# A change to a kernel

A Trainium2 kernel in raw Bass. Each change is traced through the code before it is run; then its result is given, and at the end why.

## The inputs

From the reference program:

~~~python
D_MODEL = 1024
BATCH = 1
SEQ = 512
DEPTH = 1
HEAD_DIM = 64
A_GROUPS = ((128, 1), (512, 4), (2048, 16))
A_HEADS = 4
B_Q_HEADS = 8
B_KV_HEADS = 2
B_GROUP = B_Q_HEADS // B_KV_HEADS
B_WINDOW = 128
C_HEADS = 4
X_HEADS = 4
MEM_LEN = 256
D_FF = -(-8 * D_MODEL // (3 * 256)) * 256
NUM_BUCKETS = 32
MAX_DISTANCE = 2048
BLOCK = 128
N_A_BIAS = len(A_GROUPS) * A_HEADS
N_BIAS_HEADS = N_A_BIAS + B_Q_HEADS
FGATE_BIAS = 3.0
NEG_INF = -1e30
LN_EPS = 1e-5
ALPHA = (2 * DEPTH) ** 0.25
BETA = (8 * DEPTH) ** -0.25
IN_SPLITS = (
    len(A_GROUPS) * A_HEADS * HEAD_DIM,
    len(A_GROUPS) * A_HEADS * HEAD_DIM,
    len(A_GROUPS) * A_HEADS * HEAD_DIM,
    B_Q_HEADS * HEAD_DIM,
    B_KV_HEADS * HEAD_DIM,
    B_KV_HEADS * HEAD_DIM,
    C_HEADS * HEAD_DIM,
    C_HEADS * HEAD_DIM,
    C_HEADS * HEAD_DIM,
    C_HEADS,
    3 * D_MODEL,
)
IN_WIDTH = sum(IN_SPLITS)
SPLIT_POINTS = [int(p) for p in np.cumsum(IN_SPLITS)[:-1]]
~~~

The reference program's inputs, by name, type and shape:

~~~text
x: float32 [1, 512, 1024]
mem: float32 [1, 256, 1024]
w_in: float32 [1, 1024, 6916]
b_in: float32 [1, 6916]
attn_sinks: float32 [1, 8]
w_branch_a: float32 [1, 256, 1024]
w_branch_b: float32 [1, 512, 1024]
w_branch_c: float32 [1, 256, 1024]
w_mix_out: float32 [1, 1024, 1024]
ln1_g: float32 [1, 1024]
ln1_b: float32 [1, 1024]
w_xq: float32 [1, 1024, 256]
w_xkv: float32 [1, 1024, 512]
w_xo: float32 [1, 256, 1024]
ln2_g: float32 [1, 1024]
ln2_b: float32 [1, 1024]
w_ffn_in: float32 [1, 1024, 5632]
w_ffn_out: float32 [1, 2816, 1024]
ln3_g: float32 [1, 1024]
ln3_b: float32 [1, 1024]
rel_bias: float32 [32, 20]
~~~

## The kernel

This version passes the check below. Parts that the changes do not touch are left out, as marked.

~~~python
from contextlib import ExitStack
import numpy as np
import concourse.bass as bass
from concourse import mybir
from concourse.alu_op_type import AluOpType as ALU
F32 = mybir.dt.float32
F32R = mybir.dt.float32r
BF16 = mybir.dt.bfloat16
ACT = mybir.ActivationFunctionType
P = 128
D = 1024
SEQ = 512
MEM = 256
DH = 64
KT = D // P
TT = SEQ // P
N_AH, N_G = 4, 3
N_BH, N_BKV, N_CH, N_XH = 8, 2, 4, 4
D_FF = 2816
# ... lines 20 to 29 left out
GATES = 3844
# ... lines 31 to 60 left out
T_QA, T_KA, T_KC, T_QB, T_N = 0, 6, 12, 16, 22
T_KB, T_QC, T_MASK, T_RECIP, T_WIDE = T_KA, T_KA + 2, T_KC + 2, T_QA + 2, T_QA + 4
# ... lines 63 to 67 left out
PVBC = 18
PQB = 22
PG = 31
PM = 63
# ... lines 72 to 74 left out
PXO = 77
PF = 79
PO = PF + 2 * (D_FF // P)
P_END = PO + D_FF // P
N_PAIR = D // 256
FF_T = D_FF // P
FF_PAIR = FF_T // 2
FRONT = ([("piece", 18), ("scores", 0), ("piece", 19), ("scores", 1), ("piece", 20), ("scores", 2), ("piece", 21),
          ("scores", 3), ("piece", 22), ("piece", 23), ("piece", 24), ("forward", 0), ("piece", 25), ("piece", 26),
# ... lines 84 to 94 stand in the diff
N_GROUP_PAIRS = 22
C_AT = [0, 128, 384, 768]
C_SCORES_AT = [10, 12, 14, 16]
# ... lines 98 to 108 left out
def make_jobs():
    jobs = []
    for h in range(N_AH):
        base, pair, part = 2048 * h, h - h % 2, h % 2
        even, odd = head_units(pair), head_units(pair + 1)
# ... lines 114 to 116 left out
        for at, kind, b0, first in ((1, "A1", 896, True), (3, "A2", 1408, False)):
# ... lines 118 to 131 left out
        pair, at = h - h % 2, [2048 * h + a for a in C_AT]
# ... lines 133 to 156 left out
    order, split = [], PVBC
# ... lines 158 to 167 left out
        first = 2 * j - 7 if j < 8 else C_SCORES_AT[j - 8]
# ... lines 169 to 171 left out
def build_layer(nc, A, out):
    JOBS = make_jobs() + make_cross_jobs()
# ... lines 174 to 196 left out
    for n, (j, g) in enumerate(group_list):
        kind, h, first, last = JOBS[j][1][g][2:]
        key = (j, "A12" if kind in ("A1", "A2") else kind, h)
# ... lines 200 to 222 left out
    w_f1 = A["w_ffn_in"][0].rearrange("(k p) n -> p k n", p=P)
# ... lines 224 to 227 left out
    with ExitStack() as ctx:
        def sem(name):
            return ctx.enter_context(nc.semaphore(name))
        def sb(name, shape, dt=F32, stack=None):
            return (stack or ctx).enter_context(nc.sbuf_tensor(name, shape, dt))
        sb("pad_base", [P, 96])
        raw = [sb(f"raw{i}", [P, 2048]) for i in range(2)]
        w_hi = [sb(f"w_hi{i}", [P, 1024], F32R) for i in range(2)]
        w_lo = [sb(f"w_lo{i}", [P, 1024], F32R) for i in range(2)]
# ... lines 237 to 242 stand in the diff
        sink = sb("sink", [P, N_BH])
        neg_sink = sb("neg_sink", [P, N_BH])
# ... lines 245 to 253 left out
        with ExitStack() as st:
# ... lines 255 to 266 left out
            cum3 = sb("cum3", [P, TT, 3, N_CH], F32, st)
            cparts = sb("cparts", [P, TT, N_CH, 3], BF16, st)
# ... lines 269 to 274 stand in the diff
        with ExitStack() as st:
            memt_hi = sb("memt_hi", [P, KT, MEM], F32R, st)
# ... lines 277 to 283 stand in the diff
            vbc = sb("vbc", [P, TT, VBC_N], F32, st)
            sb("pad_vbc", [P, LINE_PAD], F32, st)
# ... lines 286 to 291 left out
        with ExitStack() as st:
# ... lines 293 to 305 left out
            sb("hold_p", [P, 4 * 2048 - TT * D - 3 * SEG_N - P - N_BIAS - (SEG_N + 1) // 2 - 3 * N_BIAS - P // 2], F32, st)
# ... lines 307 to 309 left out
            moved = sb("moved", [P, TT * 2 * 24], F32, st)
            shift = sb("shift", [P, 896], BF16, st)
# ... lines 312 to 317 stand in the diff
                sg = sb("sg", [P, 6, 512], F32, st)
                mt = sb("mt", [P, 3, 512], F32, st)
            with ExitStack() as st:
# ... lines 321 to 323 left out
                with ExitStack() as st2:
# ... lines 325 to 338 left out
                xr = sb("xr", [P, SEQ], F32, st)
                xm = sb("xm", [P, SEQ], F32, st)
                sb("pad_c", [P, 2 * KT * SEQ + PAD_V - N_XH // 2 * MEM - 2 * N_XH * DH - 6 * 1024 - 3 * SEQ], F32, st)
                qx = sb("qx", [P, 2, SEQ], F32, st)
                probx = sb("probx", [P, 2, 2048], F32, st)
                ptx = sb("ptx", [P, PT_SLOTS, 512], F32, st)
                ox_hi = sb("ox_hi", [P, 2, SEQ], F32R, st)
# ... lines 346 to 352 stand in the diff
        first_hi, first_lo = sem("first_hi"), sem("first_lo")
        hi_done, lo_done, piece_done = sem("hi_done"), sem("lo_done"), sem("piece_done")
        x_in = {turn: sem(f"x_in{turn[0]}_{turn[1]}") for turn in X_TURNS}
        mem_in, small_in, resid_in = sem("mem_in"), sem("small_in"), sem("resid_in")
        table_src, one_hot_ready, rel_ready = sem("table_src"), sem("one_hot_ready"), sem("rel_ready")
        const_ready = sem("const_ready")
        turned, turn_hi, turn_lo = sem("turned"), sem("turn_hi"), sem("turn_lo")
        mem_turned, mem_hi, mem_lo = sem("mem_turned"), sem("mem_hi"), sem("mem_lo")
        seg_ps, seg_ready, seg_out, table_in = sem("seg_ps"), sem("seg_ready"), sem("seg_out"), sem("table_in")
# ... lines 362 to 373 left out
        abs_ready, act_f, lparts_ready, cum_ps, cum_ready, cumt_ps, cumt_out = (
            sem("abs_ready"), sem("act_f"), sem("lparts_ready"), sem("cum_ps"), sem("cum_ready"), sem("cumt_ps"), sem("cumt_out"))
        o_hi_done, o_lo_done = sem("o_hi_done"), sem("o_lo_done")
        o_ab_hi, o_ab_lo = sem("o_ab_hi"), sem("o_ab_lo")
        sig_done, merged_even, merged_odd = sem("sig_done"), sem("merged_even"), sem("merged_odd")
        merge_step, ffn_step = sem("merge_step"), sem("ffn_step")
        var_done = sem("var_done")
        half_norm = sem("half_norm")
        rows_done, y_done, mean_done, sq_done, rstd_done, norm_done, gb_in = (
            sem("rows_done"), sem("y_done"), sem("mean_done"), sem("sq_done"), sem("rstd_done"), sem("norm_done"), sem("gb_in"))
# ... lines 384 to 389 stand in the diff
                return 48 + h * TT + t
# ... lines 391 to 431 left out
        def split_slot(p):
            for first, n, hi, lo in ((PM + 2, 4, x_hi, x_lo), (PKX, 2, k_hi, k_lo), (PXQ, 2, c_hi, c_lo), (PXO + 1, 1, k_hi, k_lo)):
                if first <= p < first + n:
                    return hi[:, p - first, :], lo[:, p - first, :]
            if p == PXO:
# ... lines 437 to 446 stand in the diff
            if PM + 6 <= p < PM + 8:
                return p - 5
            if PKX <= p < PXQ:
                return PM
            if PXQ <= p < PVX or p == PXO:
                return PM + 8
            if PVX <= p < PXO:
                return p - 5
            if p == PXO + 1:
                return PKX + 1
            if PF <= p < PF + 2:
                return p - 3
            if PF + 2 <= p < PF + 4:
                return PXQ + 2
            if PO + FF_T - N_TAIL <= p < PO + FF_T - 2:
                return PO
            if PO + FF_T - 2 <= p:
                return p - 5
            return p - 1
        def raw_piece(p):
            hi, lo = split_slot(p)
            i, slot = piece_place(p)
# ... lines 469 to 482 left out
        def piece_place(p):
            c = chunk_of(p)
            first = 2 * c if p <= PQB + 4 else 2 * c - 1
# ... lines 486 to 488 left out
        def chunk_loads(c):
            r = raw[c % 2]
            k8 = r[:, :].rearrange("p (k c) -> p k c", k=KT)
# ... lines 492 to 497 left out
            if p < PVBC:
                n0 = 256 * (c - 3)
# ... lines 500 to 505 left out
            if c < 13:
                n0 = QB + 256 * (c - 11)
# ... lines 508 to 510 left out
            if c < 16:
                n0 = QC + 256 * (c - 14)
# ... lines 513 to 523 left out
        CG, CM, CF, CO = 16, 32, 40, 40 + 2 * FF_PAIR
        arrivals = [0, 0]
        arrive_at = {}
        for c in range(CO + FF_PAIR):
            n_dma = 6 // 2 if CG <= c < CM and (c - CG) % 4 == 3 else len(chunk_loads(c)) if c < CG or CM <= c < CF else 1
# ... lines 529 to 534 stand in the diff
            first_chunk = raw[0][:, :].rearrange("p (k c) -> p k c", k=KT)
            for n, (t, hf) in enumerate(X_TURNS):
                if t < 2:
                    cols = slice(512 * hf, 512 * hf + 512)
                    sp.dma_start(x_nat[:, t, cols], A["x"][0, t * P:(t + 1) * P, cols]).then_inc(x_in[t, hf], 16)
                elif hf == 0:
                    sp.dma_start(x_nat[:, t, :], A["x"][0, t * P:(t + 1) * P, :]).then_inc(x_in[t, hf], 16)
                if n == 0:
                    sp.dma_start(first_chunk[:, 0:4, :], chunk_loads(0)[0][1][:, 0:4, :]).then_inc(first_in, 16)
# ... lines 544 to 579 left out
            for i in range(N_PAIR):
                for q in range(4):
                    sp.wait_ge(lo_done, i * 8 + (PG + 2 * q - 2))
                    k8 = raw[q % 2][:, :].rearrange("p (k c) -> p k c", k=KT)
                    if q < 3:
                        n0 = GATES + q * D + i * 256
# ... lines 586 to 589 left out
            for c in range(CM, CF):
                load(c)
                if c == CM:
                    sp.wait_ge(o_ab_lo, N_OUT_AB)
                    sp.wait_ge(o_lo_done, KT - N_OUT_AB)
                    sp.dma_start(resid[:, :, :], A["x"][0].rearrange("(t p) n -> p t n", p=P)).then_inc(resid_in, 16)
                    for i, w in enumerate(("ln1_g", "ln1_b")):
                        sp.dma_start(gb[:, i, :], A[w][0:1, :].to_broadcast([P, D])).then_inc(gb_in, 16)
# ... lines 598 to 616 stand in the diff
            for c in range(2):
                sp.wait_ge(norm_done, 3 * TT + c)
                cols = slice(512 * c, 512 * c + 512)
                sp.dma_start(out[0, (TT - 1) * P:, cols], resid[:, TT - 1, cols]).then_inc(stored, 16)
            sp.wait_ge(stored, 16 * (TT + 1))
        @block.gpsimd
        def _(pool):
# ... lines 624 to 686 left out
            for m in range(N_OUT_AB):
# ... lines 688 to 693 left out
                pool.tensor_tensor(o_lo[:, m, :], qk[:, OUT_TILES[m], :], o_hi[:, m, :].bitcast(F32),
                                   ALU.subtract).then_inc(o_ab_lo, 1)
            def widen_cross(pair):
                c = stat_col("X", 2 * pair, 0)
                pool.wait_ge(rsum_ready, N_OUT - N_AH + pair + 1)
                if pair:
                    pool.wait_ge(recip_ps, N_OUT - N_AH + 1)
# ... lines 701 to 711 stand in the diff
        def _(act):
# ... lines 713 to 720 stand in the diff
                t, hf = n // 2, n % 2
                act.wait_ge(turned, count + 1)
                act.copy(xt_hi[:, 4 * hf:4 * hf + 4, t * P:(t + 1) * P],
                         ps[:, 2 * t + hf, :].rearrange("p (k c) -> p k c", k=4)).then_inc(turn_hi, 1)
            def first_split(q):
                act.wait_ge(first_in, 16)
                cols = slice(512 * q, 512 * q + 512)
                act.copy(w_hi[0][:, cols], raw[0][:, cols]).then_inc((first_hi, hi_done)[q], 1)
# ... lines 729 to 733 left out
            def exps(j, b):
                units = JOBS[j][0][b]
                first = bank_units_end[(j, b)] - len(units)
# ... lines 737 to 909 left out
            split(PF + 2)
            split(PF + 3)
            square(TT + 2)
# ... lines 913 to 942 stand in the diff
        @block.vector
        def _(dve):
# ... lines 945 to 948 left out
                dve.wait_ge(dve_step, chain[0])
# ... lines 950 to 956 stand in the diff
                t, hf = n // 2, n % 2
                dve.wait_ge(turn_hi, count + 1)
                at = (slice(None), slice(4 * hf, 4 * hf + 4), slice(t * P, (t + 1) * P))
                dve.tensor_tensor(xt_lo[at], ps[:, 2 * t + hf, :].rearrange("p (k c) -> p k c", k=4),
                                  f32(xt_hi[at]), ALU.subtract).then_inc(turn_lo, 1)
            def first_rest(q):
                dve.wait_ge((first_hi, hi_done)[q], 1)
# ... lines 964 to 1230 left out
            def gate_iteration(i, last):
                for q in range(8):
                    if 0 < q < 7:
                        gate_rest(i, q + 1, 0)
                    if q >= 6:
# ... lines 1236 to 1261 left out
                        dve.tensor_tensor(ml, mt[:, 0, :], f32(mh), ALU.subtract).then_inc(merge_step, 1)
            gate_iteration(0, False)
            with dve.Fori(1, N_PAIR - 1) as i:
                gate_iteration(i, False)
            gate_iteration(N_PAIR - 1, True)
            def norm_sums(n, halves=(0, 1)):
                t = n % TT
                if n == 0:
                    dve.wait_ge(resid_in, 16)
                for c in halves:
                    if (t, c) == (TT - 1, 1):
                        dve.wait_ge(piece_done, (PM + KT, PXO + 2, P_END)[n // TT])
                    else:
                        dve.wait_ge(rows_done, (2 * TT - 1) * (n // TT) + 2 * t + c + 1)
                    v = resid[:, t, c * 512:(c + 1) * 512]
                    dve.scalar_tensor_tensor(out=v, in0=v, scalar=ALPHA, in1=ps[:, 2 * t + c, :], op0=ALU.mult, op1=ALU.add,
                                             accum_out=row_sum[:, t, c:c + 1]).then_inc(y_done, 1)
# ... lines 1279 to 1281 left out
                dve.tensor_scalar(neg_mean[:, t:t + 1], row_sum[:, t, 0:1], row_sum[:, t, 1:2], -1.0 / D, ALU.add,
                                  ALU.mult).then_inc(mean_done, 1)
# ... lines 1284 to 1398 left out
            rest_of(PF + 3)
            norm_gamma(TT + 3)
# ... lines 1401 to 1439 stand in the diff
                if t < TT - 1:
                    norm_out(2 * TT + t)
# ... lines 1442 to 1445 left out
        def _(pe):
            def mm3(dst, a_hi, a_lo, b_hi, b_lo, start, stop):
                pe.matmul(dst, a_hi, b_hi, start=start, stop=False)
                pe.matmul(dst, a_lo, b_hi, start=False, stop=False)
                return pe.matmul(dst, a_hi, b_lo, start=False, stop=stop)
            def tile_piece(p, bank, a_hi=xt_hi, a_lo=xt_lo, cols=slice(0, SEQ), at=0, signal=True, ks=range(KT)):
                wh, wl = (w.rearrange("p (k c) -> p k c", k=KT) for w in split_slot(p))
# ... lines 1453 to 1463 left out
            def v_piece(p, k0, nk, cols, place, pick, x_hi=xt_hi, x_lo=xt_lo, tiles=TT):
                s = p % 2
                wh, wl = (w[s][:, 0:nk * cols].rearrange("p (k c) -> p k c", k=nk) for w in (w_hi, w_lo))
                for kk in range(nk):
                    k = k0 + kk
                    for t in range(tiles):
                        bank, c0, first, last = place(t)
# ... lines 1471 to 1725 left out
            def gate_iteration(i, first=False):
# ... lines 1727 to 1739 left out
                for b in range(2):
# ... lines 1741 to 1747 left out
                    wh, wl = (w[p % 2][:, :].rearrange("p (k c) -> p k c", k=KT) for w in (w_hi, w_lo))
# ... lines 1749 to 1755 left out
            def rows_part(p, k, t, n, a_hi, a_lo, start, stop):
                w_h, w_l = split_slot(p)
                cols = slice(n * 512, (n + 1) * 512)
                rows = slice(t * P, (t + 1) * P)
                return mm3(ps[:, 2 * t + n, :], a_hi[:, k, rows], a_lo[:, k, rows], w_h[:, cols], w_l[:, cols], start, stop)
            def rows_tail(p0, n_k, n_tail, t, a_hi, a_lo, ready=None, halves=(0, 1), part=slice(0, None)):
# ... lines 1762 to 1768 stand in the diff
                            ins = rows_part(p0 + k, k, t, n, a_hi, a_lo, k == 0, k == n_k - 1)
                            if k == n_k - 1:
# ... lines 1771 to 1884 left out
            def by_part(q, x, ks, at):
                c_h, c_l = (w.rearrange("p (k c) -> p k c", k=KT) for w in split_slot(PF + q))
                cols = slice(at, at + 256)
                dst = ps[:, q, cols]
# ... lines 1889 to 1905 left out
            for q in range(2, 4):
                pe.wait_ge(lo_done, PF + q + 1)
# ... lines 1908 to 1910 left out
            by_part(0, xt_hi, range(4), 256)
            pe.wait_ge(turn_hi, 4 * TT + 8)
            by_part(0, xt_hi, range(4, KT), 256)
            pe.wait_ge(turn_lo, 4 * TT + 8)
# ... lines 1915 to 1940 stand in the diff
            for t in range(TT):
                rows_tail(PO, FF_T, N_TAIL, t, h_hi, h_lo, lambda k: pe.wait_ge(h_done, k + 1))
def v_piece_two(pe, p, w_hi, w_lo, x_hi, x_lo, ps, k0, tiles, place, mm3, pick, part=range(4)):
    wh, wl = (w[p % 2][:, :].rearrange("p (k c) -> p k c", k=4) for w in (w_hi, w_lo))
    for kk in part:
        k = k0 + kk
        for t in tiles:
            bank, c0 = place(t)
            a_hi, a_lo = pick(x_hi, k, t), pick(x_lo, k, t)
            dst = ps[:, bank, c0:c0 + 256]
            first = k == 0 and c0 == 0
# ... lines 1952 to 1969 left out
~~~

## The check

Each version is built for the chip and then run in the instruction-level simulator with its race detector on. The run must end, and the outputs must be finite and agree with the reference within bounds. A version can fail by a data race, a semaphore race, a deadlock, NaN or inf, wrong values, a read of memory that it has not written, or a refusal by the build. The simulator fills memory that was never written with NaN and refuses most reads of bytes that still belong to an earlier tile.

## Change 1, to the kernel above

~~~diff
--- before.py
+++ after.py
@@ -84,11 +84,27 @@
           ("piece", 27), ("back", 0), ("piece", 28), ("piece", 29), ("turns", 0), ("piece", 30)])
 AMID_SCORES = 24
 GATE_AHEAD = 2
-MIX_ORDER = [2, 3, 0, 1]
+OUT_ORDER = [0, 2, 1, 3]
+N_BLOCK = 2 * (D_FF // P // 2 - 1)
 X_TURNS = [(0, 0), (1, 0), (0, 1), (1, 1), (2, 0), (2, 1), (3, 0), (3, 1)]
 X_BANK = (2, 3, 4, 5, 6, 7, 2, 3)
 BY_HALVES = (TT, TT + 1)
 N_TAIL = 6
+def products_in_order():
+    order = []
+    for n in range(N_BLOCK):
+        order.append(("P1", n))
+        if n:
+            order.append(("P4", n - 1))
+        order.append(("P5", n))
+        if n:
+            order.append(("P3", n - 1))
+        order += [("P6", n), ("P2", n), ("P7", n)]
+    return order + [("P4", N_BLOCK - 1), ("P3", N_BLOCK - 1)]
+PRODUCT = {key: m for m, key in enumerate(products_in_order())}
+LAST = N_BLOCK - 1
+def counted(p):
+    return p if p < PO else p - 2 * N_BLOCK
 def band_at(t):
     return 0 if t == 0 else P + (t - 1) * 256
 N_SELF = 12
@@ -237,6 +253,8 @@
         xt_hi = sb("xt_hi", [P, KT, SEQ], F32R)
         xt_lo = sb("xt_lo", [P, KT, SEQ], F32R)
         ident = sb("ident", [P, P])
+        with ExitStack() as st:
+            u_a = sb("u_a", [P, 512], F32, st)
         spread = sb("spread", [P, 516], BF16)
         upper = sb("upper", [P, 256], BF16)
         bias_t = sb("bias_t", [P, 54])
@@ -269,6 +287,8 @@
             gates_t = sb("gates_t", [P, SEQ], BF16, st)
             pick = sb("pick", [P, 2, N_CH // 2], BF16, st)
             sb("pad_line", [P, PAD_LINE], F32, st)
+        with ExitStack() as st:
+            s3_lo = sb("s3_lo", [P, D], F32R, st)
         norm_part = sb("norm_part", [P, D])
         zero = sb("zero", [P, 256])
         sb("hold_small", [P, HOLD_SMALL - 256])
@@ -277,7 +297,9 @@
             memt_lo = sb("memt_lo", [P, KT, MEM], F32R, st)
         sa = sb("sa", [P, 2, 512])
         ht = sb("ht", [P, 512])
-        sb("hold_mem", [P, 2 * KT * MEM - 3 * 512])
+        s1_hi = sb("s1_hi", [P, D], F32R)
+        s1_lo = sb("s1_lo", [P, D], F32R)
+        w_t1 = sb("w_t1", [P, 4, P])
         with ExitStack() as st:
             qk = sb("qk", [P, T_N, SEQ], F32, st)
             va = sb("va", [P, TT, 768], F32, st)
@@ -312,6 +334,10 @@
         PAD_V = TT * (768 + VBC_N) - KT * SEQ + LINE_PAD
         with ExitStack() as keep:
             resid = sb("resid", [P, TT, D], F32, keep)
+            with ExitStack() as st:
+                s2_hi = sb("s2_hi", [P, D], F32R, st)
+                s2_lo = sb("s2_lo", [P, D], F32R, st)
+                w_t2 = sb("w_t2", [P, 4, P], F32, st)
             gb = sb("gb", [P, 2, D], F32, keep)
             squares = sb("squares", [P, D], BF16, keep)
             with ExitStack() as st:
@@ -346,7 +372,11 @@
                 ox_lo = sb("ox_lo", [P, 2, SEQ], F32R, st)
             with ExitStack() as st:
                 h_hi = sb("h_hi", [P, FF_T, SEQ], F32R, st)
+                with ExitStack() as st2:
+                    sb("hold_h", [P, 6 * SEQ], F32, st2)
+                    sums = sb("sums", [P, 8, 4, 256], F32, st2)
                 h_lo = sb("h_lo", [P, FF_T, SEQ], F32R, st)
+                s3_hi = sb("s3_hi", [P, D], F32R, st)
         ps = ctx.enter_context(nc.psum_tensor("ps", [P, 8, 512], F32))
         raw_in = [sem(f"raw_in{i}") for i in range(2)]
         first_in = sem("first_in")
@@ -384,6 +414,16 @@
         memkv_out, xq_ps, xq_out, zero_ready = sem("memkv_out"), sem("xq_ps"), sem("xq_out"), sem("zero_ready")
         xm_done, ox_hi_done, oxl_done = sem("xm_done"), sem("ox_hi_done"), sem("oxl_done")
         silu_done, h_done = sem("silu_done"), sem("h_done")
+        half_in = [sem(f"half_in{i}") for i in range(2)]
+        left_sum, sum_done, sum3_done, sum_hi, sum_lo = (
+            sem("left_sum"), sem("sum_done"), sem("sum3_done"), sem("sum_hi"), sem("sum_lo"))
+        right_sum = sem("right_sum")
+        t1_done, t2_done, t3_done, t4_done = sem("t1_done"), sem("t2_done"), sem("t3_done"), sem("t4_done")
+        op_hi, op_lo, prod_done = sem("op_hi"), sem("op_lo"), sem("prod_done")
+        seed_done, u2_done, u3_done, c22_done, c12_done = (
+            sem("seed_done"), sem("u2_done"), sem("u3_done"), sem("c22_done"), sem("c12_done"))
+        silu0_done, silu1_done = sem("silu0_done"), sem("silu1_done")
+        m0_done, m1_done, hh_done = sem("m0_done"), sem("m1_done"), sem("hh_done")
         stored = sem("stored")
         def stat_col(kind, h, t):
             if kind == "X":
@@ -437,10 +477,55 @@
                 return c_hi[:, 2, :], c_lo[:, 2, :]
             if PF + 2 <= p < PF + 4:
                 return c_hi[:, PF + 3 - p, :], c_lo[:, PF + 3 - p, :]
+            if p == PO:
+                return s1_hi[:, :], s1_lo[:, :]
             if PO + FF_T - N_TAIL <= p < PO + FF_T - 2:
                 i = 2 * (p - (PO + FF_T - N_TAIL))
                 return (x[:, i:i + 2, :].rearrange("p k c -> p (k c)") for x in (xt_hi, xt_lo))
             return w_hi[p % 2][:, :], w_lo[p % 2][:, :]
+        def quarter(x):
+            return x[:, :].rearrange("p (k c) -> p k c", k=4)
+        def x_sum(j, part):
+            if j == 4:
+                return (xt_hi, xt_lo)[part][:, 0:4, 256:512]
+            return quarter(((s1_hi, s1_lo), (s2_hi, s2_lo), (s3_hi, s3_lo))[j - 1][part])
+        def left_operand(kind, part):
+            x = (xt_hi, xt_lo)[part]
+            if kind == "P1":
+                return x[:, 0:4, 0:256]
+            if kind == "P2":
+                return x[:, 4:8, 0:256]
+            if kind == "P4":
+                return x[:, 4:8, 256:512]
+            return x_sum({"P5": 1, "P6": 2, "P7": 3, "P3": 4}[kind], part)
+        F11, F12, F21, F22, SUM1, SUM2, SUM3, SUM4 = (sums[:, i, :, :] for i in range(8))
+        def w_quarter(n, row, col):
+            k8 = raw[n % 2][:, :].rearrange("p (k c) -> p k c", k=KT)
+            return k8[:, 4 * row:4 * row + 4, P * col:P * col + P]
+        def right_operand(kind, n):
+            if kind == "P1":
+                return w_quarter(n, 0, 0)
+            if kind == "P2":
+                return w_quarter(n, 1, 0)
+            if kind == "P3":
+                return w_quarter(n, 1, 1)
+            if kind == "P5":
+                return w_t1[:, :, :]
+            if kind == "P7":
+                return w_quarter(n, 0, 1)
+            return w_t2[:, :, :]
+        def op_slot(m, part):
+            w = (w_hi, w_lo)[part][m % 4 // 2]
+            return quarter(w[:, 512 * (m % 2):512 * (m % 2) + 512])
+        def bank_a(n):
+            return ps[:, 4 + 2 * (n % 2), 0:256]
+        def bank_b(n):
+            return ps[:, 5 + 2 * (n % 2), 0:256]
+        def bank_c(n):
+            return ps[:, 2 + n % 2, 256:512]
+        def held(n):
+            return u_a if n % 2 == 0 else ht
+        LO, HI = slice(0, 256), slice(256, 512)
         def slot_spent(p):
             if PM + 2 <= p < PM + 6:
                 return PM
@@ -529,6 +614,7 @@
             arrivals[c % 2] += 16 * n_dma
             arrive_at[c] = arrivals[c % 2]
         G_ARR = [32, 64]
+        F_IN = [arrive_at[CF - 2], arrive_at[CF - 1]]
         block = ctx.enter_context(nc.Block())
         @block.sync
         def _(sp):
@@ -598,19 +684,31 @@
             sp.wait_ge(norm_done, TT)
             for i, w in enumerate(("ln2_g", "ln2_b")):
                 sp.dma_start(gb[:, i, :], A[w][0:1, :].to_broadcast([P, D])).then_inc(gb_in, 16)
-            for i in range(FF_PAIR):
-                for q in range(2):
-                    sp.wait_ge(lo_done, i * 4 + (PF + 2 * q - 2))
-                    n0 = i * 256 + q * D_FF
-                    sp.dma_start(raw[q][:, :].rearrange("p (k c) -> p k c", k=KT),
-                                 w_f1[:, :, n0:n0 + 256]).then_inc(raw_in[q], 16)
-            sp.wait_ge(norm_done, 2 * TT)
-            for i, w in enumerate(("ln3_g", "ln3_b")):
-                sp.dma_start(gb[:, i, :], A[w][0:1, :].to_broadcast([P, D])).then_inc(gb_in, 16)
+            for q in range(2):
+                sp.wait_ge(lo_done, PF + 2 * q - 2)
+                sp.dma_start(raw[q][:, :].rearrange("p (k c) -> p k c", k=KT),
+                             w_f1[:, :, q * D_FF:q * D_FF + 256]).then_inc(raw_in[q], 16)
+            for n in range(N_BLOCK):
+                q = n % 2
+                if n < 2:
+                    sp.wait_ge(lo_done, PF + 2 * q + 2)
+                else:
+                    sp.wait_ge(op_lo, PRODUCT["P3", n - 2] + 1)
+                k8 = raw[q][:, :].rearrange("p (k c) -> p k c", k=KT)
+                n0 = (1 + n // 2) * 256 + q * D_FF
+                sp.dma_start(k8[:, 0:4, :], w_f1[:, 0:4, n0:n0 + 256]).then_inc(half_in[q], 16)
+                sp.dma_start(k8[:, 4:8, :], w_f1[:, 4:8, n0:n0 + 256]).then_inc(raw_in[q], 16)
             for n in range(FF_PAIR):
-                sp.wait_ge(lo_done, PO + 2 * n - 2)
+                if n < 2:
+                    sp.wait_ge(op_lo, PRODUCT["P3", LAST - 1 + n] + 1)
+                else:
+                    sp.wait_ge(lo_done, counted(PO + 2 * n - 2))
                 sp.dma_start(raw[n % 2][:, :].rearrange("p (k c) -> p k c", k=2),
                              w_f2[:, 2 * n:2 * n + 2, :]).then_inc(raw_in[n % 2], 16)
+                if n == 1:
+                    sp.wait_ge(prod_done, PRODUCT["P6", LAST] + 1)
+                    for i, w in enumerate(("ln3_g", "ln3_b")):
+                        sp.dma_start(gb[:, i, :], A[w][0:1, :].to_broadcast([P, D])).then_inc(gb_in, 16)
             for t in range(TT - 1):
                 sp.wait_ge(norm_done, 2 * TT + t + 1)
                 sp.dma_start(out[0, t * P:(t + 1) * P, :], resid[:, t, :]).then_inc(stored, 16)
@@ -701,11 +799,31 @@
                 by_head = rsum[:, c:c + 2 * TT].rearrange("p (h t) -> p t h", t=TT)
                 pool.tensor_copy(xw[:, :, :].rearrange("p t (h d) -> p t h d", h=2),
                                  by_head.unsqueeze(3).to_broadcast([P, TT, 2, DH])).then_inc(recip_wide, 1)
+            def left_sums():
+                pool.wait_ge(turn_lo, 4 * TT + 4)
+                pool.tensor_tensor(F11, xt_hi[:, 0:4, LO].bitcast(F32), xt_lo[:, 0:4, LO].bitcast(F32), ALU.add).then_inc(left_sum, 1)
+                pool.tensor_tensor(F12, xt_hi[:, 4:8, LO].bitcast(F32), xt_lo[:, 4:8, LO].bitcast(F32), ALU.add).then_inc(left_sum, 1)
+                pool.wait_ge(left_sum, 1)
+                pool.wait_ge(right_sum, 1)
+                pool.tensor_tensor(SUM3, F11, F21, ALU.subtract).then_inc(sum3_done, 1)
+            def weight_sums(n):
+                pool.wait_ge(half_in[n % 2], 16 * (1 + n // 2))
+                if n:
+                    pool.wait_ge(t2_done, n)
+                    pool.wait_ge(op_lo, PRODUCT["P5", n - 1] + 1)
+                pool.tensor_tensor(w_t1[:, :, :], w_quarter(n, 0, 1), w_quarter(n, 0, 0), ALU.subtract).then_inc(t1_done, 1)
+                pool.wait_ge(raw_in[n % 2], F_IN[n % 2] + 16 * (2 + n // 2))
+                pool.wait_ge(t1_done, n + 1)
+                pool.tensor_tensor(w_quarter(n, 0, 1), w_quarter(n, 1, 1), w_quarter(n, 0, 1), ALU.subtract).then_inc(t3_done, 1)
             for n in range(3 * TT):
                 t = n % TT
                 if n == TT:
                     widen_cross(0)
                     widen_cross(1)
+                if n == 2 * TT:
+                    left_sums()
+                    for b in range(N_BLOCK):
+                        weight_sums(b)
                 pool.wait_ge(var_done, n + 1)
                 pool.tensor_tensor(rstd[:, t:t + 1], var[:, t:t + 1], half[:, 0:1], ALU.pow).then_inc(rstd_done, 1)
         @block.scalar
@@ -713,8 +831,12 @@
             def split(p):
                 c = chunk_of(p)
                 act.wait_ge(raw_in[c % 2], arrive_at[c])
-                if p >= 2:
-                    act.wait_ge(piece_done, slot_spent(p))
+                if p == PO:
+                    act.wait_ge(prod_done, PRODUCT["P5", LAST] + 1)
+                elif PO < p < PO + 3 or PO + FF_T - N_TAIL <= p < PO + FF_T - 2:
+                    act.wait_ge(prod_done, PRODUCT["P7", LAST] + 1 if p == PO + 1 else len(PRODUCT))
+                elif p >= 2:
+                    act.wait_ge(piece_done, counted(slot_spent(p)) if p < PO else counted(slot_spent(p) + 2) - 2)
                 src, hi, _ = raw_piece(p)
                 act.copy(hi, src).then_inc(hi_done, 1)
             def turn_drain(n, count):
@@ -913,30 +1035,109 @@
             square(TT + 3)
             turn_tile(2, 2)
             turn_tile(2, 3)
-            F_BASE = [arrive_at[CF - 2], arrive_at[CF - 1]]
-            def ffn_split(i, q, wrap):
-                p = PF + q
-                slot = (q // 2) % 2
-                act.wait_ge(raw_in[slot], (i + wrap) * 16 + (F_BASE[slot] + 16))
-                act.wait_ge(piece_done, (i + wrap) * 4 + (p - 1))
-                v = raw[slot][:, :].rearrange("p (k c) -> p k c", k=KT)[:, :, (q % 2) * P:(q % 2 + 1) * P]
-                act.copy(w_hi[p % 2][:, :].rearrange("p (k c) -> p k c", k=KT), v).then_inc(hi_done, 1)
-            def ffn_iteration(i, first=False, last=False):
-                for q in range(4):
-                    if last and q == 3:
-                        split(PO)
-                    elif not (first and q < 3):
-                        ffn_split(i, (q + 1) % 4, (q + 1) // 4)
-                    if q < 2:
-                        act.wait_ge(piece_done, i * 4 + (PF + q + 1))
-                        if not first:
-                            act.wait_ge(h_done, i * 2)
-                        act.activation(sa[:, q, :], ps[:, q, :], ACT.Silu).then_inc(silu_done, 1)
-            ffn_iteration(0, first=True)
-            with act.Fori(1, FF_PAIR - 1) as i:
-                ffn_iteration(i)
-            ffn_iteration(FF_PAIR - 1, last=True)
-            for n in range(1, FF_T):
+            def first_silu(q):
+                act.wait_ge(piece_done, PF + q + 1)
+                act.activation(sa[:, q, :], ps[:, q, :], ACT.Silu).then_inc(silu_done, 1)
+            def sum_round(j):
+                if j == 3:
+                    act.wait_ge(sum3_done, 1)
+                else:
+                    act.wait_ge(sum_done, min(j, 3))
+                if j == 4:
+                    act.wait_ge(piece_done, PF + 4)
+                act.copy(x_sum(j, 0), (SUM1, SUM2, SUM3, SUM4)[j - 1]).then_inc(sum_hi, 1)
+            def op_round(kind, n):
+                if n > LAST:
+                    return
+                m = PRODUCT[kind, n]
+                if kind == "P1":
+                    act.wait_ge(half_in[n % 2], 16 * (1 + n // 2))
+                elif kind in ("P2", "P3"):
+                    act.wait_ge(raw_in[n % 2], F_IN[n % 2] + 16 * (2 + n // 2))
+                else:
+                    act.wait_ge({"P5": t1_done, "P6": t2_done, "P7": t3_done, "P4": t4_done}[kind], n + 1)
+                if m >= 4:
+                    act.wait_ge(prod_done, m - 3)
+                else:
+                    act.wait_ge(piece_done, PF + 2)
+                act.copy(op_slot(m, 0), right_operand(kind, n)).then_inc(op_hi, 1)
+            def seed(n):
+                act.wait_ge(prod_done, PRODUCT["P1", n] + 1)
+                if n < 2:
+                    act.wait_ge(h_done, n + 1)
+                elif n % 2:
+                    act.wait_ge(m0_done, 2 * (n // 2))
+                act.copy(bank_c(n), bank_a(n)).then_inc(seed_done, 1)
+            def hold_u2(n):
+                act.wait_ge(prod_done, PRODUCT["P6", n] + 1)
+                if n % 2:
+                    act.wait_ge(h_done, 2 * (n // 2) + 2)
+                act.copy(held(n)[:, LO], bank_c(n)).then_inc(u2_done, 1)
+            def hold_u3(n):
+                act.wait_ge(prod_done, PRODUCT["P7", n] + 1)
+                act.copy(held(n)[:, HI], bank_c(n)).then_inc(u3_done, 1)
+            def silu_left(n):
+                act.wait_ge(prod_done, PRODUCT["P2", n] + 1)
+                act.wait_ge(h_done, n + 1)
+                act.activation(sa[:, 0, LO], bank_a(n), ACT.Silu).then_inc(silu0_done, 1)
+            def silu_right(n):
+                act.wait_ge(prod_done, PRODUCT["P4", n] + 1)
+                act.activation(sa[:, 0, HI], bank_c(n), ACT.Silu).then_inc(silu0_done, 1)
+            def silu_second(n):
+                act.wait_ge(c22_done, n + 1)
+                act.wait_ge(c12_done, n + 1)
+                if n == 0:
+                    act.wait_ge(h_done, 2)
+                else:
+                    act.wait_ge(m1_done, n // 2)
+                act.activation(sa[:, 1, :], u_a[:, :], ACT.Silu).then_inc(silu1_done, 1)
+            def round_first(j):
+                act.wait_ge(m0_done, 2 * j + 2)
+                act.copy(h_hi[:, 2 * j + 2, :], sa[:, 0, :]).then_inc(hh_done, 1)
+            def round_second(j):
+                act.wait_ge(m1_done, j + 1)
+                act.copy(h_hi[:, 2 * j + 3, :], ht[:, :]).then_inc(hh_done, 1)
+            def ffn_block(n):
+                odd, j = n % 2, n // 2 - 1
+                if n:
+                    hold_u3(n - 1)
+                    op_round("P3", n - 1)
+                seed(n)
+                op_round("P6", n)
+                if odd:
+                    silu_right(n - 1)
+                op_round("P2", n)
+                op_round("P7", n)
+                if not odd and n:
+                    round_first(j)
+                hold_u2(n)
+                op_round("P1", n + 1)
+                if odd:
+                    silu_second(n - 1)
+                else:
+                    silu_left(n)
+                op_round("P4", n)
+                op_round("P5", n + 1)
+                if not odd and n:
+                    round_second(j)
+            first_silu(0)
+            sum_round(1)
+            first_silu(1)
+            sum_round(2)
+            op_round("P1", 0)
+            op_round("P5", 0)
+            sum_round(3)
+            for n in range(N_BLOCK):
+                ffn_block(n)
+                if n == 0:
+                    sum_round(4)
+            split(PO)
+            hold_u3(LAST)
+            op_round("P3", LAST)
+            split(PO + 1)
+            round_first(LAST // 2)
+            round_second(LAST // 2)
+            for n in range(2, FF_T):
                 split(PO + n)
             for t in range(TT):
                 square(2 * TT + t)
@@ -950,7 +1151,7 @@
             def f32(ap):
                 return ap.bitcast(F32)
             def rest_of(p):
-                dve.wait_ge(hi_done, p + 1)
+                dve.wait_ge(hi_done, counted(p) + 1)
                 src, hi, lo = raw_piece(p)
                 dve.tensor_tensor(lo, src, f32(hi), ALU.subtract).then_inc(lo_done, 1)
             def turn_drain(n, count):
@@ -1401,39 +1602,114 @@
             norm_end(TT + 3)
             turn_tile(2, 2)
             turn_tile(2, 3)
-            def ffn_rest(i, q, wrap):
-                p = PF + q
-                slot, s = (q // 2) % 2, p % 2
-                dve.wait_ge(hi_done, (i + wrap) * 4 + (p + 1))
-                v = raw[slot][:, :].rearrange("p (k c) -> p k c", k=KT)[:, :, (q % 2) * P:(q % 2 + 1) * P]
-                dve.tensor_tensor(w_lo[s][:, :].rearrange("p (k c) -> p k c", k=KT), v,
-                                  f32(w_hi[s][:, :]).rearrange("p (k c) -> p k c", k=KT), ALU.subtract).then_inc(lo_done, 1)
-            def ffn_iteration(i, first=False, last=False):
-                for q in range(4):
-                    if last and q == 3:
-                        rest_of(PO)
-                    elif not (first and q < 3):
-                        ffn_rest(i, (q + 1) % 4, (q + 1) // 4)
-                    if q >= 2:
-                        b = q - 2
-                        dve.wait_ge(piece_done, i * 4 + (PF + q + 1))
-                        dve.wait_ge(silu_done, i * 2 + (b + 1))
-                        at = bass.ds(i * 1024 + b * 512, 512)
-                        hh = h_hi[:, :, :].rearrange("p k c -> p (k c)")[:, at]
-                        hl = h_lo[:, :, :].rearrange("p k c -> p (k c)")[:, at]
-                        if not (first and b == 0):
-                            dve.wait_ge(ffn_step, i * 4 + 2 * b)
-                            dve.wait_ge(h_done, i * 2 + b)
-                        dve.tensor_tensor(ht[:, :], ps[:, 2 + b, :], sa[:, b, :], ALU.mult).then_inc(ffn_step, 1)
-                        dve.wait_ge(ffn_step, i * 4 + (2 * b + 1))
-                        dve.tensor_copy(hh, ht[:, :]).then_inc(ffn_step, 1)
-                        dve.wait_ge(ffn_step, i * 4 + (2 * b + 2))
-                        dve.tensor_tensor(hl, ht[:, :], f32(hh), ALU.subtract).then_inc(h_done, 1)
-            ffn_iteration(0, first=True)
-            with dve.Fori(1, FF_PAIR - 1) as i:
-                ffn_iteration(i)
-            ffn_iteration(FF_PAIR - 1, last=True)
-            for n in range(1, FF_T):
+            def first_hidden(b):
+                dve.wait_ge(piece_done, PF + b + 3)
+                dve.wait_ge(silu_done, b + 1)
+                if b:
+                    dve.wait_ge(h_done, 1)
+                dve.tensor_tensor(ht[:, :], ps[:, 2 + b, :], sa[:, b, :], ALU.mult).then_inc(ffn_step, 1)
+                dve.wait_ge(ffn_step, 2 * b + 1)
+                dve.tensor_copy(h_hi[:, b, :], ht[:, :]).then_inc(ffn_step, 1)
+                dve.wait_ge(ffn_step, 2 * b + 2)
+                dve.tensor_tensor(h_lo[:, b, :], ht[:, :], f32(h_hi[:, b, :]), ALU.subtract).then_inc(h_done, 1)
+            def sum_rest(j):
+                dve.wait_ge(sum_hi, j)
+                dve.tensor_tensor(x_sum(j, 1), (SUM1, SUM2, SUM3, SUM4)[j - 1], f32(x_sum(j, 0)), ALU.subtract).then_inc(sum_lo, 1)
+            def op_rest(kind, n):
+                if n > LAST:
+                    return
+                m = PRODUCT[kind, n]
+                dve.wait_ge(op_hi, m + 1)
+                dve.tensor_tensor(op_slot(m, 1), right_operand(kind, n), f32(op_slot(m, 0)), ALU.subtract).then_inc(op_lo, 1)
+            def weight_t2(n):
+                dve.wait_ge(t1_done, n + 1)
+                dve.wait_ge(raw_in[n % 2], F_IN[n % 2] + 16 * (2 + n // 2))
+                if n:
+                    dve.wait_ge(op_lo, PRODUCT["P4", n - 1] + 1)
+                dve.tensor_tensor(w_t2[:, :, :], w_quarter(n, 1, 1), w_t1[:, :, :], ALU.subtract).then_inc(t2_done, 1)
+            def weight_t4(n):
+                dve.wait_ge(op_lo, PRODUCT["P6", n] + 1)
+                dve.tensor_tensor(w_t2[:, :, :], w_quarter(n, 1, 0), w_t2[:, :, :], ALU.subtract).then_inc(t4_done, 1)
+            def add_c22(n):
+                dve.wait_ge(u3_done, n + 1)
+                dve.tensor_tensor(held(n)[:, HI], bank_b(n), held(n)[:, HI], ALU.add).then_inc(c22_done, 1)
+            def add_c12(n):
+                dve.wait_ge(prod_done, PRODUCT["P3", n] + 1)
+                dve.wait_ge(u2_done, n + 1)
+                dve.tensor_tensor(held(n)[:, LO], bank_b(n), held(n)[:, LO], ALU.add).then_inc(c12_done, 1)
+            def times_left(j):
+                dve.wait_ge(prod_done, PRODUCT["P2", 2 * j + 1] + 1)
+                dve.wait_ge(silu0_done, 2 * j + 1)
+                dve.tensor_tensor(sa[:, 0, LO], bank_a(1), sa[:, 0, LO], ALU.mult).then_inc(m0_done, 1)
+            def times_right(j):
+                dve.wait_ge(prod_done, PRODUCT["P4", 2 * j + 1] + 1)
+                dve.wait_ge(silu0_done, 2 * j + 2)
+                dve.tensor_tensor(sa[:, 0, HI], bank_c(1), sa[:, 0, HI], ALU.mult).then_inc(m0_done, 1)
+            def times_second(j):
+                dve.wait_ge(c22_done, 2 * j + 2)
+                dve.wait_ge(c12_done, 2 * j + 2)
+                dve.wait_ge(silu1_done, j + 1)
+                dve.tensor_tensor(ht[:, :], ht[:, :], sa[:, 1, :], ALU.mult).then_inc(m1_done, 1)
+            def hidden_rest(j, second):
+                f = 2 * j + 2 + second
+                dve.wait_ge(hh_done, f - 1)
+                dve.tensor_tensor(h_lo[:, f, :], ht[:, :] if second else sa[:, 0, :], f32(h_hi[:, f, :]),
+                                  ALU.subtract).then_inc(h_done, 1)
+            def ffn_block(n):
+                odd, j = n % 2, n // 2 - 1
+                if n:
+                    add_c22(n - 1)
+                    op_rest("P3", n - 1)
+                weight_t2(n)
+                op_rest("P6", n)
+                if not odd and n:
+                    times_right(j)
+                if odd and n > 1:
+                    hidden_rest(j, 1)
+                op_rest("P2", n)
+                op_rest("P7", n)
+                weight_t4(n)
+                if n:
+                    add_c12(n - 1)
+                op_rest("P1", n + 1)
+                if not odd and n:
+                    hidden_rest(j, 0)
+                    times_second(j)
+                op_rest("P4", n)
+                op_rest("P5", n + 1)
+                if odd:
+                    times_left(n // 2)
+            dve.wait_ge(turn_lo, 4 * TT + 8)
+            dve.tensor_tensor(F21, f32(xt_hi[:, 0:4, HI]), f32(xt_lo[:, 0:4, HI]), ALU.add).then_inc(right_sum, 1)
+            dve.tensor_tensor(F22, f32(xt_hi[:, 4:8, HI]), f32(xt_lo[:, 4:8, HI]), ALU.add).then_inc(right_sum, 1)
+            dve.wait_ge(right_sum, 2)
+            dve.tensor_tensor(SUM1, F21, F22, ALU.add).then_inc(sum_done, 1)
+            dve.wait_ge(left_sum, 2)
+            dve.wait_ge(sum_done, 1)
+            dve.tensor_tensor(SUM2, SUM1, F11, ALU.subtract).then_inc(sum_done, 1)
+            dve.wait_ge(sum_done, 2)
+            dve.tensor_tensor(SUM4, F12, SUM2, ALU.subtract).then_inc(sum_done, 1)
+            sum_rest(1)
+            first_hidden(0)
+            op_rest("P1", 0)
+            op_rest("P5", 0)
+            sum_rest(2)
+            for n in range(N_BLOCK):
+                ffn_block(n)
+                if n == 0:
+                    first_hidden(1)
+                    sum_rest(3)
+                    sum_rest(4)
+            rest_of(PO)
+            add_c22(LAST)
+            op_rest("P3", LAST)
+            times_right(LAST // 2)
+            add_c12(LAST)
+            rest_of(PO + 1)
+            times_second(LAST // 2)
+            hidden_rest(LAST // 2, 0)
+            hidden_rest(LAST // 2, 1)
+            for n in range(2, FF_T):
                 rest_of(PO + n)
             for t in range(TT):
                 norm_sums(2 * TT + t)
@@ -1762,7 +2038,7 @@
                 ks = range(n_k - n_tail, n_k)[part]
                 if t == 0:
                     for k in ks:
-                        pe.wait_ge(lo_done, p0 + k + 1)
+                        pe.wait_ge(lo_done, counted(p0 + k) + 1)
                         if ready:
                             ready(k)
                         for n in range(2):
@@ -1915,26 +2191,59 @@
             by_part(0, xt_lo, range(KT), 256).then_inc(piece_done, 1)
             for q in range(1, 4):
                 tile_piece(PF + q, q, cols=slice(256, 512), at=256)
-            def ffn_piece(i, q):
-                p = PF + q
-                pe.wait_ge(lo_done, i * 4 + (p + 1))
-                wh, wl = (w[p % 2][:, :].rearrange("p (k c) -> p k c", k=KT) for w in (w_hi, w_lo))
-                for k in range(KT):
-                    ins = mm3(ps[:, q, :], wh[:, k, :], wl[:, k, :], xt_hi[:, k, :], xt_lo[:, k, :], k == 0, k == KT - 1)
-                ins.then_inc(piece_done, 1)
-            with pe.Fori(1, FF_PAIR) as i:
-                for q in range(4):
-                    if q == 0:
-                        pe.wait_ge(silu_done, i * 2)
-                    if q == 2:
-                        pe.wait_ge(h_done, i * 2)
-                    ffn_piece(i, q)
+            def product(kind, n):
+                m = PRODUCT[kind, n]
+                pe.wait_ge(op_lo, m + 1)
+                if n == 0 and kind in ("P5", "P6", "P7", "P3"):
+                    pe.wait_ge(sum_lo, {"P5": 1, "P6": 2, "P7": 3, "P3": 4}[kind])
+                if kind == "P1" and n >= 2:
+                    if n % 2:
+                        pe.wait_ge(m0_done, 2 * (n // 2) - 1)
+                    else:
+                        pe.wait_ge(silu0_done, n - 1)
+                elif kind == "P5" and n >= 2:
+                    pe.wait_ge(c12_done, n - 1)
+                elif kind == "P6":
+                    pe.wait_ge(seed_done, n + 1)
+                elif kind == "P7":
+                    pe.wait_ge(u2_done, n + 1)
+                elif kind == "P4":
+                    pe.wait_ge(u3_done, n + 1)
+                elif kind == "P3":
+                    pe.wait_ge(c22_done, n + 1)
+                w_h, w_l = op_slot(m, 0), op_slot(m, 1)
+                x_h, x_l = left_operand(kind, 0), left_operand(kind, 1)
+                dst = (bank_a if kind in ("P1", "P2") else bank_b if kind in ("P5", "P3") else bank_c)(n)
+                clear = kind in ("P1", "P5")
+                for k in range(4):
+                    pe.matmul(dst, w_h[:, k, :], x_h[:, k, :], start=clear and k == 0, stop=False, skip_group_check=True)
+                    pe.matmul(dst, w_l[:, k, :], x_h[:, k, :], start=False, stop=False, skip_group_check=True)
+                    ins = pe.matmul(dst, w_h[:, k, :], x_l[:, k, :], start=False, stop=k == 3, skip_group_check=True)
+                ins.then_inc(prod_done, 1)
+            for n in range(N_BLOCK):
+                product("P1", n)
+                if n:
+                    product("P4", n - 1)
+                product("P5", n)
+                if n:
+                    product("P3", n - 1)
+                product("P6", n)
+                product("P2", n)
+                product("P7", n)
+            product("P4", LAST)
+            product("P3", LAST)
             for k in range(FF_T - N_TAIL):
-                pe.wait_ge(lo_done, PO + k + 1)
+                pe.wait_ge(lo_done, counted(PO + k) + 1)
                 pe.wait_ge(h_done, k + 1)
-                for t in MIX_ORDER:
-                    if k == 0 and t < 2:
-                        pe.wait_ge(h_done, FF_T - 1 + t)
+                for t in OUT_ORDER:
+                    if k == 0 and t == 2:
+                        pe.wait_ge(c12_done, LAST)
+                        pe.wait_ge(silu0_done, LAST)
+                    if k == 0 and t == 1:
+                        pe.wait_ge(silu0_done, LAST + 1)
+                        pe.wait_ge(m0_done, LAST + 1)
+                    if k == 0 and t == 3:
+                        pe.wait_ge(c12_done, LAST + 1)
                     for n in range(2):
                         ins = rows_part(PO + k, k, t, n, h_hi, h_lo, k == 0, False)
                 ins.then_inc(piece_done, 1)
~~~

### Trace

1. The hunks, in order.
 - Constants: `MIX_ORDER` goes. `N_BLOCK`, `PRODUCT`, `LAST`, `counted` and `OUT_ORDER` come.
 - SBUF: new `u_a`, `s1_*`, `s2_*`, `s3_*`, `w_t1`, `w_t2` and `sums`, partly overlaying `spread`, `norm_part`, `gb`, `squares` and `h_lo`.
 - Semaphores: `half_in`, the sum, weight and product counters, `silu0_done`, `m0_done`, `hh_done` and others.
 - Helpers: `split_slot` sends PO to `s1`; operand, bank and slot functions are added.
 - Sync: FFN weight loads by blocks, `w_f2` loads, a later ln3 load.
 - Pool: `left_sums`, `weight_sums`.
 - ScalarE and VectorE: the dynamic FFN loops become unrolled blocks.
 - TensorE: `ffn_piece` is replaced by `product`, and the output order changes.

2. Constants. FF_T = 22, FF_PAIR = 11, N_BLOCK = 20, PF = 79, PO = 79 + 44 = 123, P_END = 145. Block 0 makes products 0 to 4 and each later block makes 7, so block 19 starts at 5 + 7·18 = 131. Then P1 = 131, P4(18) = 132, P5 = 133, P3(18) = 134, P6 = 135, P2 = 136, P7 = 137, P4(19) = 138, P3(19) = 139. That is 140 products. `counted(123)` = 83 = PF + 4.

3. Algebra. S1 = A21+A22, S2 = S1−A11, S3 = A11−A21, S4 = A12−S2. T1 = B12−B11, T2 = B22−T1, T3 = B22−B12, and `weight_t4` forms B21−T2, so P4 is added. Bank a gives P1+P2 = C11. Bank c gives P1, +P6 = U2, +P7 = U3, +P4 = C21. `held` LO = U2+P5+P3 = C12, and HI = U3+P5 = C22. The identities hold.

4. PSUM bits. Do P6, P7 and P4, none with `start`, add onto the ScalarE seed in banks 2 and 3? The Trainium skill's PSUM page says engine writes leave the bits alone, and in this kernel only a clearing matmul clears them. The last matmuls there are `tile_piece(PF + q, q, cols=slice(256, 512), at=256)`, which write columns 256:512, and no product uses `start` in banks 2 or 3. The bits are set, so the seed is accumulated on. P1 and P5 start in banks 4/6 and 5/7, separate banks. This closes.

5. Bank order within a block. `seed(n)` waits for P1. P6 waits `seed_done`, P7 waits `u2_done`, P4 waits `u3_done`, and P3 waits `c22_done`, after VectorE has read P5. P1(n) for even n waits `silu0_done` n−1, which is `silu_left(n-2)`. P5(n) waits `c12_done` n−1, which is `add_c12(n-2)`. These close.

6. Operand slots. Slot m%4 is refilled on ScalarE after `prod_done >= m-3`, so product m−4 is done. The low half follows `op_hi`. PO+1 = 124 goes to `w_hi[0]`, last used by m = 136 and 137, and it waits for P7(19) to finish. PO+2 goes to `w_hi[1]`, last used by 138 and 139, and it waits 140. PO goes to `s1`, after P5(19). All close.

7. Overlays. `s1_hi`, `s1_lo` and `w_t1` are 1024+1024+512 = 2560 words, equal to the old 4096−1536 hold. `s2_hi`+`s2_lo` equal `gb` at 2048 words. `w_t2` is 512 words, as is `squares`. The ln3 load waits `prod_done` past P6(19), the last reader of `s2`. `sums` starts 6·512 words into `h_lo`, so it lies over `h_lo` tiles 6 to 21. Tile 6 is first written by `hidden_rest(2, 0)`, long after `sum_rest(4)`. Pool reaches `left_sums` only after `var_done` for every tile of the second norm, so the cross-output reads are over. `u_a` covers 2048 bytes, of which `spread`, `upper`, `bias_t` and the sinks take about 1824. The tensors after them are in left-out lines, so that edge stays undecided. The space total cannot be formed either.

8. Arrival counts. `F_IN[q]` plus 16 for chunks 40/41 plus 16 per block gives `F_IN + 16*(2 + n//2)`. Twenty blocks equal chunks 42 to 61, so `arrive_at[62]` still matches. `half_in` gives 16 per block of its parity. These close.

9. `hi_done` and `lo_done`. The 40 FFN pieces in the removed loops no longer raise them, and `rest_of`, `rows_tail`, the output loop and the `w_f2` loads now use `counted`. For example, PO waits 84 and is the 84th. This closes.

10. `piece_done`. The removed `ffn_piece` carried `ins.then_inc(piece_done, 1)` inside `pe.Fori(1, FF_PAIR)` over four q, which is 40 increments. `product` raises `prod_done` instead. After PF+3 the count is 83. The output phase adds one for each of 16 k in `ins.then_inc(piece_done, 1)`, and the tail covers 6 more pieces, so the end value should be 105. The split waits were moved: PO+3 waits `counted(PO+4)-2` = 85, which PO and PO+1 supply.

11. Which other waits use `piece_done` with a number above 83? `norm_sums` has, for (t, c) = (TT−1, 1), `dve.wait_ge(piece_done, (PM + KT, PXO + 2, P_END)[n // TT])`. No hunk touches this line, nor `P_END = PO + D_FF // P`. Called as `norm_sums(2 * TT + t)` with t = 3, n = 11 and n // TT = 2, so it waits for 145.

12. Could the count reach 145 by increments in the left-out part of `rows_tail`? The other uses test this. The first norm's wait is PM+KT = 71 and the second's is PXO+2 = 79 = PF, after which `first_silu(0)` waits PF+1 for the next piece as a count. So a projection of K pieces through `rows_tail` adds one per piece. In the old code 83 + 40 + 22 = 145 exactly. Now 83 + 22 = 105, forty short. The diff's only `rows_tail` edit is its `lo_done` wait, and no added line raises `piece_done` apart from the retained output-loop increment.

13. Consequence. VectorE stops at the last half of tile 3 of the third norm. `norm_done` never reaches 3·TT, so sync never stores the last tile and `stored` never reaches 16·(TT+1). Nothing else frees VectorE, so this happens on every schedule.

14. Weighing. The product chain, slots and banks close where printed. The end of `u_a` over unseen tensors is only possible trouble. The stale `P_END` wait is certain. The forecast is a hang at the third norm.

Verdict before the run: it deadlocks (chance of passing: 4 in 100).

### Result

The version deadlocked.

~~~text
DeadlockException: Deadlock detected!
simulate(): machine quiescent with 12 timeline(s) still parked — deadlock:
  The program has branches, so an instruction said to be still to come may never run.
  Core 0: DVE is stuck at I-3921 (TensorScalarPtr, kernel.py:1478): piece_done (Sem107) is 105 and must be >= 145. Everything found on this core that adds to it has run; PE I-9347 (Matmult, kernel.py:1726) is the last in program order.
  Core 0: SP is stuck at I-299 (DMACopy, kernel.py:718): norm_done (Sem182) is 11 and must be >= 12. DVE I-3929 (TensorScalarPtr, kernel.py:1493) would add 1, but comes 4 instructions after I-3921, where DVE is stuck; 1 more instruction would add to it.
  Core 0: PL is stuck at I-584 (TensorTensor, kernel.py:828): var_done (Sem175) is 11 and must be >= 12. ACT I-2165 (Activation, kernel.py:995) would
~~~

## Trying a fix

Steps 11 and 12 found this fault. DVE is stuck in `norm_sums` on `piece_done`, 105 against `P_END` = 145: the 40 increments of the removed `ffn_piece`. SP and PL wait on `norm_done` and `var_done` behind it. The wait has to use `counted(P_END)` = 105.

~~~diff
--- before.py
+++ after.py
@@ -1472,5 +1472,5 @@
                 for c in halves:
                     if (t, c) == (TT - 1, 1):
-                        dve.wait_ge(piece_done, (PM + KT, PXO + 2, P_END)[n // TT])
+                        dve.wait_ge(piece_done, (PM + KT, PXO + 2, counted(P_END))[n // TT])
                     else:
                         dve.wait_ge(rows_done, (2 * TT - 1) * (n // TT) + 2 * t + c + 1)
~~~

`counted(145)` is 105, the value at which the message shows `piece_done` at rest after the last matmul in program order, so the wait ends exactly when the last half of tile 3 is complete. The first two norms keep 71 and 79. No count, tile or space total changes. The run reached the last norm half, so the remaining risk is wrong values in the product chain or over the overlays, which only the finished run would report, or a race in the instructions after that wait. Chance of passing: 80 in 100.

The patched version passed the check.

The run confirms the repair in the simulator; the patched version was not run on a chip. The patch cures the fault: the last norm half still waits for the last output piece. It gives up no overlap and no part of the change. No other printed wait on `piece_done` keeps the old total.

## Why change 1 failed

The deciding rule comes from the code: a wait's threshold must not exceed the total that the program's increments can reach. Before the change, the 10 trips of `pe.Fori(1, FF_PAIR)` with 4 pieces each supplied what `P_END` counts on. A chip would hang too, since no instruction can supply the missing increments; the Trainium skill's page on debugging hangs lists unsatisfiable semaphore waits as a cause.

The trace in hindsight. The forecast was right, and steps 10 to 12 decided it. Step 12 inferred the one increment per tail piece, because the lines of `rows_tail` that would raise it are left out; the final count bears it out. Step 7 left open whether `u_a`, 2048 bytes over about 1824 printed ones, reaches live tensors. The patched version has the same layout and passed, so in the simulator nothing there fails the check. Its pass likewise supports, for the simulator only, the closings on seeded accumulation, operand slots and overlays in steps 4 to 8.

To carry over. When a change moves a block's increments to a new semaphore, list every remaining wait on the old one, including thresholds in shared helpers and constants such as `P_END`, and recount each against the increments left.
